# A change to a kernel

A Trainium2 kernel in raw Bass. Each change is traced through the code before it is run; then its result is given, and at the end why.

## The inputs

From the reference program:

~~~python
D_MODEL = 2048
BATCH = 1
SEQ = 256
DEPTH = 1
N_HEADS = 16
QK_NOPE_DIM = 128
QK_ROPE_DIM = 64
QK_HEAD_DIM = QK_NOPE_DIM + QK_ROPE_DIM
V_HEAD_DIM = 128
Q_LORA_RANK = 512
KV_LORA_RANK = 512
ROPE_THETA = 10000.0
Q_BLOCK = 128
POOL_WINDOWS = (2, 4, 8, 16)
POOL_GROUPS = 4
POOL_GROUP_DIM = D_MODEL // 8
POOL_WIDTH = POOL_GROUPS * POOL_GROUP_DIM
N_BRANCHES = 2
D_FF = (8 * D_MODEL + 3 * 256 - 1) // (3 * 256) * 256
EPS = 1e-6
IN_SPLITS = (Q_LORA_RANK, KV_LORA_RANK, QK_ROPE_DIM, POOL_WIDTH, N_BRANCHES * D_MODEL)
D_IN = sum(IN_SPLITS)
CHUNK = 64
SB_HEADS = 8
SB_HEAD_DIM = 128
SB_WIDTH = SB_HEADS * SB_HEAD_DIM
SGU_GROUPS = 8
SGU_GROUP_DIM = 128
SGU_WIDTH = SGU_GROUPS * SGU_GROUP_DIM
SGU_LEN = 128
D_FF_2 = 4 * D_MODEL
IN_COLS = 3 * SB_WIDTH + 2 * SGU_WIDTH + 2 * D_MODEL
_drawn_inputs = setup_inputs
def setup_inputs(seed=0):
    out = dict(first_inputs(seed))
    for name, value in second_inputs(seed + 1).items():
        if name != "x":
            out[name + "_2"] = value
    return out
def setup_inputs(seed=0):
    import zlib
    import numpy as np
    out = dict(_drawn_inputs(seed))
    spreads = {}
    factors = {'attn_norm_g': 4.413,
     'b_gate': 8.0,
     'q_a_norm_g': 8.0,
     'kv_a_norm_g': 8.0,
     'q_norm_g': 8.0,
     'k_norm_g': 8.0,
     'pool_scale': 14.532,
     'ffn_norm_g': 12.816,
     'g_q_2': 200.0,
     'g_k_2': 200.0,
     'sgu_ln_g_2': 38.384,
     'sgu_ln_b_2': 200.0,
     'b_spatial_2': 31.616,
     'g_mix_2': 5.24,
     'g_ff_2': 8.0}
    for name, (base, spread) in spreads.items():
        noise = np.random.default_rng([zlib.crc32(name.encode()), seed]).standard_normal(out[name].shape)
        drawn = base * np.exp(spread * noise) if base else spread * noise
        out[name] = __import__('jax').numpy.asarray(drawn.astype(out[name].dtype))
    for name, factor in factors.items():
        out[name] = (out[name] * factor).astype(out[name].dtype)
    return out
~~~

## The kernel

This version passes the check below. Parts that the changes do not touch are left out, as marked.

~~~python
import numpy as np
import concourse.bass as bass
from concourse import mybir
F32 = mybir.dt.float32
F32R = mybir.dt.float32r
I32 = mybir.dt.int32
ALU = mybir.AluOpType
ACT = mybir.ActivationFunctionType
AX = mybir.AxisListType
P = 128
TOK = 2
S = TOK * P
D = 2048
KC = D // P
N = 512
# ... lines 16 to 39 left out
SPLIT = 4
# ... lines 41 to 56 left out
PLAN = [
# ... lines 58 to 64 left out
    ("ffn_first", 1, [FULL, FULL]),
# ... lines 66 to 71 left out
    ("out2", 1, [FULL] * 4),
    ("ffn2_first", 1, [FULL]),
# ... lines 74 to 76 left out
class At:
    def __init__(self, name, i=0):
        gran = panel = 0
        for stage, turns, panels in PLAN:
            sizes = [k // 2 for k, _ in panels]
            if stage == name:
                break
            gran += turns * sum(sizes)
            panel += turns * len(panels)
        self.i, self.panels = i, panels
        self.gran0, self.panel0 = gran, panel
        self.starts = [sum(sizes[:p]) for p in range(len(sizes) + 1)]
        self.per = self.starts[-1]
        assert turns == 1 or self.per % (2 * RAW) == 0
    def gran(self, p, k=0):
        return self.i * self.per + (self.gran0 + self.starts[p] + k)
    def slot(self, p, k=0):
        return (self.gran0 + self.starts[p] + k) % SPLIT
    def raw_slot(self, p, k=0):
        return (self.gran0 + self.starts[p] + k) // 2 % RAW
    def loads(self, p, k=0):
        return self.i * (16 * self.per // (2 * RAW)) + 16 * ((self.gran0 + self.starts[p] + k) // (2 * RAW) + 1)
    def end(self, p):
        return self.gran(p, self.panels[p][0] // 2)
    def panel(self, p):
        return self.i * len(self.panels) + (self.panel0 + p)
    def pair(self, p):
        return (self.panel0 + p) % 2
def two_blocks(nc, x, positions, attn_norm_g, w_in, b_gate, q_a_norm_g, w_q_b, kv_a_norm_g, w_kv_b,
# ... lines 106 to 117 left out
    lhs_hi = place("lhs_hi", [P, KC, S], F32R)
    lhs_lo = place("lhs_lo", [P, KC, S], F32R)
    raw = place("raw", [P, RAW, 4, N])
    w_hi = place("w_hi", [P, SPLIT, 2, N], F32R)
    w_lo = place("w_lo", [P, SPLIT, 2, N], F32R)
    mix = place("mix", [P, TOK, 2 * D])
# ... lines 124 to 138 left out
    def part(start, *shape):
        size = int(np.prod(shape))
        ap = arena[:, start:start + size]
        if len(shape) == 2:
            return ap.rearrange("p (a b) -> p a b", a=shape[0])
        if len(shape) == 3:
            return ap.rearrange("p (a b c) -> p a b c", a=shape[0], b=shape[1])
        return ap
    gain = part(0, D)
    pool_a = part(2048, 4, 384)
    gain_cq = part(3584, N)
    gain_ckv = part(4096, N)
    junk = part(4608, N)
    q_rows = part(0, TOK, 2, QK)
    k_rows = part(768, TOK, 2, QK)
    v_rows = part(1536, TOK, 2, VDIM)
    q_tn = part(2048, 2, S)
    k_tn = part(2560, 2, S)
    p_t = part(2048, 2, 384)
    q_tr = part(3072, 2, S)
    k_tr = part(3584, 2, S)
    gate_tmp = part(3072, TOK, N)
    probs = part(4096, 2, 384)
    squares = part(4096, TOK, 2, QK)
    rope_a = part(4096, TOK, 2, ROPE)
    rope_b = part(4352, TOK, 2, ROPE)
    gain_q = part(5120, QK)
    gain_k = part(5312, QK)
    bias = part(5504, N)
    act_f = part(2048, TOK, N)
# ... lines 169 to 174 stand in the diff
    z_neg = part(0, 384)
    z_pos = part(384, 384)
    z_abs = part(768, 384)
    att = part(1152, 384)
    k_head = part(1536, S)
    v_head = part(1792, TOK, P)
    gain_qk = mix[:, 0, D:2 * D]
    qk_rows = mix[:, 1, D:D + 1024].rearrange("p (a b) -> p a b", a=TOK)
    qk_sq = mix[:, 1, D + 1024:2 * D].rearrange("p (a b) -> p a b", a=TOK)
    ln_g, ln_b = mix[:, 0, 0:SGU], mix[:, 0, SGU:2 * SGU]
    ws_raw = mix[:, 1, 0:1024].rearrange("p (g j) -> p g j", g=GROUPS)
    ws_t = mix[:, 1, 1024:2048].rearrange("p (g i) -> p g i", g=GROUPS)
    w_grp = act_t[:, 8:16, :].rearrange("p (g c) d -> p g c d", g=4)
    gain_rows = act_t[0:KC, 0, 0:P]
    cq_rows = mix[:, :, D:D + N]
    ckv_rows = mix[:, :, D + N:D + 2 * N]
    u_rows = mix[:, :, D + 2 * N:2 * D]
    ident = con[:, C_ID:C_ID + P]
    causal = con[:, C_CAUSAL:C_CAUSAL + 384]
    after = con[:, C_AFTER:C_AFTER + P]
# ... lines 195 to 209 left out
    sem = nc.alloc_semaphore
# ... lines 211 to 213 left out
    gran_used = sem("gran_used")
# ... lines 215 to 229 left out
    turned = sem("turned")
    lhs_hi_ready = sem("lhs_hi_ready")
    lhs_ready = sem("lhs_ready")
# ... lines 233 to 240 left out
    mix_ones = sem("mix_ones")
    kr_sq = sem("kr_sq")
    gate_in = sem("gate_in")
    gate_out = sem("gate_out")
    q_sq = sem("q_sq")
    kv_sq = sem("kv_sq")
    qk_done = sem("qk_done")
    qk_turned = sem("qk_turned")
    qk_copied = sem("qk_copied")
    scored = sem("scored")
    max_ready = sem("max_ready")
    exp_done = sem("exp_done")
    p_ready = sem("p_ready")
    p_turned = sem("p_turned")
    p_copied = sem("p_copied")
    av_done = sem("av_done")
# ... lines 257 to 262 stand in the diff
    hid_hi_ready = sem("hid_hi_ready")
    hid_lo_ready = sem("hid_lo_ready")
    qk2_sq = sem("qk2_sq")
    qk2_ready = sem("qk2_ready")
    qk2_turned = sem("qk2_turned")
    qk2_copied = sem("qk2_copied")
    gelu_done = sem("gelu_done")
    ln_done = sem("ln_done")
    ws_turned = sem("ws_turned")
    ws_ready = sem("ws_ready")
    sgu_mm = sem("sgu_mm")
    sgu_rows = sem("sgu_rows")
    sgu_turned = sem("sgu_turned")
    keys_copied = sem("keys_copied")
    values_copied = sem("values_copied")
    z_done = sem("z_done")
# ... lines 279 to 286 left out
    def hid_rows(low, c0):
        return low[:, c0:c0 + 4, :].rearrange("p c (t a i) -> p (c t) a i", t=TOK, a=4)
# ... lines 289 to 291 left out
    with block:
        @block.sync
        def _(sp):
            def load(at, p, w, col, row0=0, groups=None):
                kch, n = at.panels[p]
                for g in range(kch // 4) if groups is None else groups:
                    k = 2 * g
                    sp.wait_ge(lo_ready, at.gran(p, k) + 2)
# ... lines 300 to 306 left out
            for b in range(4):
# ... lines 308 to 312 left out
                load(at, 0, w1, COL_POOL, groups=[b])
            for p, col in enumerate((COL_POOL + N, COL_KR, 0, COL_KV)):
                load(at, p + 1, w1, col)
            with sp.Fori(0, 2) as i:
# ... lines 317 to 323 left out
            with sp.Fori(0, (PAIRS - 2) // 2) as i:
# ... lines 325 to 336 left out
            at = At("ffn_first")
# ... lines 338 to 344 left out
            with sp.Fori(0, NB1 - 2) as i:
# ... lines 346 to 352 left out
            with sp.Fori(0, 2) as i:
# ... lines 354 to 359 left out
            with sp.Fori(0, 4) as i:
                load(At("mix2", i), 0, w_ob_2[0], i * N)
                load(At("mix2", i), 1, w_oa_2[0], i * N)
            for p in range(4):
                load(At("out2"), p, w_out_2[0], p * N)
            load(At("ffn2_first"), 0, w_ff1_2[0], 0)
# ... lines 366 to 369 left out
            with sp.Fori(0, NB2 - 2) as i:
# ... lines 371 to 381 left out
        def _(pool):
# ... lines 383 to 394 left out
            to_all(gain_ckv, kv_a_norm_g[0], "cq")
            pool.dma_start(pool_a, pool_mats).then_inc(loaded["pool"], 16)
            pool.dma_start(w_grp, w_pool_grp[0].rearrange("g (c p) d -> p g c d", p=P)
                           ).then_inc(loaded["pool"], 16)
            pool.wait_ge(low_turned, 4)
            nc.gpsimd.memset(mix[:, :, D:2 * D], 1.0).then_inc(mix_ones, 1)
            to_all(bias, b_gate[0, 0:N], "bias")
            with pool.Fori(1, PAIRS) as u:
                pool.wait_ge(bias_used, u)
                to_all(bias, b_gate[0, bass.ds(u * N, N)], "bias")
            def move_hid(b, first=False):
                pool.wait_ge(hid_flipped, b + 1)
                if not first:
                    pool.wait_ge(hid_lo_ready, b)
                pool.sem_inc(hid_moving, 1)
                for f in range(4):
# ... lines 411 to 418 stand in the diff
            pool.wait_ge(side_go, 2)
            to_all(gain, g_mix_2[0], "gain")
            to_all(gain_qk[:, 0:SB], g_q_2[0].rearrange("h d -> (h d)"), "qk2")
            to_all(gain_qk[:, SB:2 * SB], g_k_2[0].rearrange("h d -> (h d)"), "qk2")
            pool.wait_ge(side_go, 3)
            to_all(ln_g, sgu_ln_g_2[0], "ln")
            to_all(ln_b, sgu_ln_b_2[0], "ln")
# ... lines 426 to 431 stand in the diff
        def _(act):
            def hi(at, p, k0, k1, after_panel=None):
                for k in range(k0, k1):
                    width = at.panels[p][1] if after_panel is None else after_panel
                    act.wait_ge(raw_loaded[at.raw_slot(p, k)], at.loads(p, k))
                    act.wait_ge(gran_used, at.gran(p, k) + 1)
                    h = (at.gran0 + at.starts[p] + k) % 2
                    nc.scalar.activation(w_hi[:, at.slot(p, k), :, 0:width],
                                         raw[:, at.raw_slot(p, k), 2 * h:2 * h + 2, 0:width],
                                         ACT.Copy).then_inc(hi_ready, 1)
            def panel_done(at, p):
                act.wait_ge(gran_used, at.end(p) + SPLIT)
            def root(n_before, dst, src):
                act.wait_ge(ms_ready, n_before + 1)
                nc.scalar.activation(dst, src, ACT.Sqrt).then_inc(rms_ready, 1)
            def squares_of(b, at=None, p=None):
                if at is not None:
                    act.wait_ge(evac_done, at.panel(p) + 1 + EVAC_CREDIT)
                for t in range(TOK):
                    nc.scalar.activation(mix[:, 1, 2 * D - N:2 * D], xres[:, t, b * N:(b + 1) * N],
                                         ACT.Square, accum_out=x_ss[:, t, b:b + 1])
                    act.drain()
                if b == 3:
                    act.sem_inc(sumsq, 1)
# ... lines 456 to 462 stand in the diff
                nc.scalar.activation(lhs_hi[:, 4 * kq:4 * kq + 4, t * P:(t + 1) * P],
                                     aux[:, p % 4, :].rearrange("p (c t) -> p c t", c=4),
                                     ACT.Copy).then_inc(lhs_hi_ready, 1)
            def pieces(r, kq, free=None):
                piece(r, 2 * kq, free)
                piece(r, 2 * kq + 1, free)
            def scaled_pieces(kq):
                for p in (2 * kq, 2 * kq + 1):
                    t = p % 2
                    act.wait_ge(scaled, p + 1)
# ... lines 473 to 486 stand in the diff
                pieces(r, 3, at.gran(p, 8) + SPLIT)
                hi(nxt, 0, 6, 8)
            act.sem_inc(gran_used, SPLIT)
            at = At("in")
            for b in range(4):
                scaled_pieces(b)
                hi(at, 0, 2 * b, 2 * b + 2)
                if b:
                    act.wait_ge(x_loaded[b - 1], 16)
                    squares_of(b - 1)
            act.wait_ge(x_loaded[3], 16)
            squares_of(3)
            hi(at, 1, 0, 2)
            x_norm(0)
            hi(at, 1, 2, 8)
            act.wait_ge(angles, 1)
# ... lines 503 to 513 left out
            for p in range(2, 5):
# ... lines 515 to 526 left out
                if p == 4:
                    for b in range(4):
                        act.wait_ge(pool_mm, b + 1)
                        nc.scalar.activation(act_t[:, 2 * b:2 * b + 2, :],
                                             aux[:, b, :].rearrange("p (c t) -> p c t", c=2), ACT.Copy)
                    act.drain().then_inc(pool_out, 1)
            nxt = At("pool")
            hi(nxt, 0, 0, 4)
            for j in range(8):
                act.wait_ge(pool_mm, 4 + j // 2 + 1)
                act.wait_ge(loaded["cols"], 32)
                nc.scalar.activation(low_hi[:, j, :], aux[:, j // 2, (j % 2) * S:(j % 2 + 1) * S], ACT.Copy,
# ... lines 539 to 541 left out
            with act.Fori(0, 2) as i:
# ... lines 543 to 545 left out
            def turned_low():
                for q in range(4):
                    act.wait_ge(low_turned, q + 1)
                    c0, t = 4 * (q // 2), q % 2
                    nc.scalar.activation(low_hi[:, c0:c0 + 4, t * P:(t + 1) * P],
                                         aux[:, q, :].rearrange("p (c t) -> p c t", c=4),
                                         ACT.Copy).then_inc(low_hi_ready, 1)
            def attend_a(u):
                root(u + 2, inv, inv)
            def attend_b(u):
                act.wait_ge(qk_turned, u)
                nc.scalar.activation(q_tn, aux[:, 0, :].rearrange("p (h t) -> p h t", h=2), ACT.Copy)
                nc.scalar.activation(k_tn, aux[:, 1, :].rearrange("p (h t) -> p h t", h=2), ACT.Copy)
                nc.scalar.activation(q_tr[0:ROPE], aux[0:ROPE, 2, :].rearrange("p (h t) -> p h t", h=2),
                                     ACT.Copy)
                nc.scalar.activation(k_tr[0:ROPE], aux[0:ROPE, 3, :].rearrange("p (h t) -> p h t", h=2),
                                     ACT.Copy)
# ... lines 563 to 572 left out
            def attend_d(u):
                act.wait_ge(p_turned, u)
                nc.scalar.activation(p_t, aux[:, 2:4, 0:384], ACT.Copy).then_inc(p_copied, 1)
            def attend_e(u):
                act.wait_ge(av_done, u)
                nc.scalar.activation(act_t[:, bass.ds(u * 2 - 2, 2), :],
                                     aux[:, 0, :].rearrange("p (h t) -> p h t", h=2), ACT.Copy
# ... lines 580 to 584 left out
            def rows_kv(at, p, u):
# ... lines 586 to 589 left out
                nc.scalar.activation(v_rows, kv[:, :, :, NOPE:NOPE + VDIM], ACT.Copy)
# ... lines 591 to 621 left out
            with act.Fori(0, (PAIRS - 2) // 2) as i:
# ... lines 623 to 639 left out
            bridge(1, at, 5, At("out"))
            at, nxt = At("out"), At("ffn_first")
# ... lines 642 to 646 left out
            bridge(2, at, 3, nxt, lambda: squares_of(2, at, 2))
            squares_of(3, at, 3)
            def hid_turn(b, c0=0):
                act.wait_ge(hid_moved, b * 256 + 256)
                nc.scalar.activation(hid_rows(low_hi, c0), hid_t.rearrange("p a n i -> p n a i"),
                                     ACT.Copy).then_inc(hid_hi_ready, 1)
# ... lines 653 to 659 left out
            at = At("ffn_first")
# ... lines 661 to 678 left out
            with act.Fori(0, NB1 - 2) as i:
                block(At("ffn", i), i)
            at, nxt = At("ffn_last"), At("in2")
# ... lines 682 to 684 left out
            pieces(3, 0)
            hi(at, 6, 8, 10)
            squares_of(1, at, 7)
            pieces(3, 1)
            hi(at, 6, 10, 12)
            squares_of(2, at, 8)
            pieces(3, 2)
            hi(nxt, 0, 4, 6)
            squares_of(3, at, 9)
            pieces(3, 3)
            hi(nxt, 0, 6, 8)
            at = At("in2")
            def values2(at, p):
                panel_done(at, p)
                for t in range(TOK):
                    nc.scalar.activation(vb[:, t, (p - 8) * N:(p - 7) * N], pairs[at.pair(p)][:, t, :],
                                         ACT.Copy, scale=x_inv[:, t:t + 1])
                act.drain().then_inc(gelu_done, 1)
            def next_key(head):
                nc.scalar.activation(k_head, qk_t[:, bass.ds(head + 8, 1), :].rearrange("p a t -> p (a t)"),
                                     ACT.Copy)
# ... lines 706 to 709 left out
            for p in range(1, 10):
                panel_done(at, p - 1)
                src = pairs[at.pair(p - 1)]
                if p <= 4:
# ... lines 714 to 721 left out
                    for t in range(TOK):
                        act.wait_ge(qk2_turned, 2 * p + t - 1)
                        nc.scalar.activation(qk_t[:, 4 * p - 4:4 * p, t * P:(t + 1) * P],
                                             aux[:, t, :].rearrange("p (c t) -> p c t", c=4),
                                             ACT.Copy).then_inc(qk2_copied, 1)
                    hi(at, p, 10, 12)
                elif p <= 8:
# ... lines 729 to 733 left out
                    if p == 6:
                        act.wait_ge(ws_turned, 1)
                        for b in range(2):
                            nc.scalar.activation(ws_t[:, 4 * b:4 * b + 4, :],
                                                 aux[:, b, :].rearrange("p (g i) -> p g i", g=4), ACT.Copy)
# ... lines 739 to 741 left out
                else:
                    values2(at, 8)
                    hi(at, 9, 4, 6)
                    for b in range(4):
                        act.wait_ge(sgu_turned, b + 1)
                        nc.scalar.activation(act_t[:, 2 * b:2 * b + 2, :],
                                             aux[:, b, :].rearrange("p (c t) -> p c t", c=2), ACT.Copy)
# ... lines 749 to 751 left out
            def head2(at, p, head, last=False):
# ... lines 753 to 758 left out
                nc.scalar.activation(v_head, vb[:, :, bass.ds(head * P, P)], ACT.Copy)
# ... lines 760 to 766 left out
                if last:
                    for kq in range(3):
                        act.wait_ge(gran_used, at.gran(p, 2 * kq + 2) + SPLIT)
# ... lines 770 to 775 left out
                for t in range(TOK):
                    nc.scalar.activation(mix[:, t, bass.ds(head * N, N)], pairs[at.pair(p)][:, t, :],
# ... lines 778 to 780 left out
                nc.scalar.activation(act_t[:, bass.ds(head + 8, 1), :].rearrange("p a t -> p (a t)"),
                                     aux[:, 2, 0:S], ACT.Copy)
                act.drain().then_inc(av_stored, 1)
            with act.Fori(0, SB_HEADS // 2 - 1) as i:
# ... lines 785 to 790 left out
            with act.Fori(1, 3) as i:
                hi(At("mix2", i), 0, 4, 12)
            bridge(4, At("mix2", 3), 0, At("out2"))
            at, nxt = At("out2"), At("ffn2_first")
# ... lines 795 to 799 left out
            bridge(5, at, 3, nxt, lambda: squares_of(2, at, 2))
            squares_of(3, at, 3)
            at = At("ffn2_first")
# ... lines 803 to 817 left out
            with act.Fori(0, NB2 - 2) as i:
# ... lines 819 to 823 left out
        def _(dve):
            v = nc.vector
            def lo(at, p, k0, k1, width=None):
                for k in range(k0, k1):
                    n = at.panels[p][1] if width is None else width
                    h = (at.gran0 + at.starts[p] + k) % 2
                    dve.wait_ge(hi_ready, at.gran(p, k) + 1)
                    v.tensor_tensor(w_lo[:, at.slot(p, k), :, 0:n],
                                    raw[:, at.raw_slot(p, k), 2 * h:2 * h + 2, 0:n],
                                    w_hi[:, at.slot(p, k), :, 0:n].bitcast(F32),
                                    ALU.subtract).then_inc(lo_ready, 1)
            def panel_done(at, p):
                dve.wait_ge(gran_used, at.end(p) + SPLIT)
            def inverse_root(n_roots, dst, src, count, between=None):
                v.tensor_scalar(dst, src, 1.0 / count, EPS, ALU.mult, ALU.add).then_inc(ms_ready, 1)
                if between is not None:
                    between()
# ... lines 841 to 848 left out
                dve.sem_inc(x_inv_ready, 1)
            def gained(b):
                c = slice(b * N, (b + 1) * N)
                v.tensor_tensor(mix[:, :, c], xres[:, :, c],
                                gain[:, c].unsqueeze(1).broadcast_to([P, TOK, N]), ALU.mult
                                ).then_inc(rows_ready, 2)
            def pieces(n_hi, kq):
                for p in (2 * kq, 2 * kq + 1):
                    dst = slice(p % 2 * P, (p % 2 + 1) * P)
                    dve.wait_ge(lhs_hi_ready, n_hi + p + 1)
                    v.tensor_tensor(lhs_lo[:, 4 * kq:4 * kq + 4, dst],
                                    aux[:, p % 4, :].rearrange("p (c t) -> p c t", c=4),
                                    lhs_hi[:, 4 * kq:4 * kq + 4, dst].bitcast(F32),
                                    ALU.subtract).then_inc(lhs_ready, 1)
            def refill(n_hi, kq):
                dve.wait_ge(lhs_hi_ready, n_hi + kq + 1)
# ... lines 865 to 880 stand in the diff
                lo(nxt, 0, 6, 8)
            def rope(dst, src, tmp_a, tmp_b, heads):
                def table(t):
                    return t if heads is None else t.unsqueeze(2).broadcast_to([P, TOK, heads, ROPE])
                def halves(ap):
                    if heads is None:
                        return ap[:, :, 0:HALF], ap[:, :, HALF:ROPE]
                    return ap[:, :, :, 0:HALF], ap[:, :, :, HALF:ROPE]
                c, s = table(cosd[:]), table(sind[:])
                v.tensor_tensor(tmp_a, src, c, ALU.mult)
                v.tensor_tensor(halves(tmp_b)[0], halves(src)[1], halves(s)[0], ALU.mult)
                v.tensor_tensor(halves(tmp_b)[1], halves(src)[0], halves(s)[1], ALU.mult)
                dve.drain()
                v.tensor_tensor(dst, tmp_a, tmp_b, ALU.add)
                dve.drain()
            def rope_angles():
# ... lines 897 to 931 left out
            for b in range(4):
                for p in (2 * b, 2 * b + 1):
                    dve.wait_ge(turned, p + 1)
                    v.tensor_tensor(mix[:, p % 2, b * N:(b + 1) * N].rearrange("p (c t) -> p c t", c=4),
# ... lines 936 to 938 left out
                for p in (2 * b, 2 * b + 1):
                    t = p % 2
                    dve.wait_ge(lhs_hi_ready, p + 1)
                    v.tensor_tensor(lhs_lo[:, 4 * b:4 * b + 4, t * P:(t + 1) * P],
                                    mix[:, t, b * N:(b + 1) * N].rearrange("p (c t) -> p c t", c=4),
                                    lhs_hi[:, 4 * b:4 * b + 4, t * P:(t + 1) * P].bitcast(F32),
                                    ALU.subtract).then_inc(lhs_ready, 1)
# ... lines 946 to 986 left out
            nxt = At("pool")
            lo(nxt, 0, 0, 4)
            for j in range(8):
                dve.wait_ge(low_hi_ready, j // 2 * 2 + 2)
                v.scalar_tensor_tensor(low_lo[:, j, :], aux[:, j // 2, (j % 2) * S:(j % 2 + 1) * S],
                                       cols[:, j:j + 1], low_hi[:, j, :].bitcast(F32),
                                       ALU.mult, ALU.subtract).then_inc(low_ready, 1)
# ... lines 994 to 996 left out
            with dve.Fori(0, 2) as i:
                at = At("pool", i)
                for p in range(2):
                    lo(at, p, 4, 8)
                    panel_done(at, p)
                    v.tensor_copy(mix[:, :, bass.ds(i * (2 * N) + p * N, N)], pairs[at.pair(p)][:]
                                  ).then_inc(evac_done, 1)
            def turned_low():
                for q in range(4):
                    dve.wait_ge(low_hi_ready, 8 + q + 1)
                    c0, t = 4 * (q // 2), q % 2
                    v.tensor_tensor(low_lo[:, c0:c0 + 4, t * P:(t + 1) * P],
                                    aux[:, q, :].rearrange("p (c t) -> p c t", c=4),
                                    low_hi[:, c0:c0 + 4, t * P:(t + 1) * P].bitcast(F32),
                                    ALU.subtract).then_inc(low_ready, 1)
# ... lines 1012 to 1047 left out
            def sub(at, p, u, has_last, last=False):
# ... lines 1049 to 1078 left out
                m = mix[:, :, bass.ds(u * N, N)]
# ... lines 1080 to 1094 left out
            with dve.Fori(0, (PAIRS - 2) // 2) as i:
# ... lines 1096 to 1098 left out
            def add_branch(pair, col):
                a = mix[:, :, bass.ds(col + D, N)]
                m = mix[:, :, bass.ds(col, N)]
# ... lines 1102 to 1104 left out
                dve.drain().then_inc(rows_ready, 2)
            def add_x(at, p, col, pair=None):
                panel_done(at, p)
                xs = xres[:, :, col:col + N]
                ps = pairs[at.pair(p) if pair is None else pair][:]
                v.tensor_tensor(xs, xs, ps, ALU.add)
                dve.drain().then_inc(evac_done, 1)
            at = At("attn_o")
            attend_a(PAIRS)
            attend_b(PAIRS)
            lo(at, 0, 4, 10)
            attend_c(PAIRS)
            lo(at, 0, 10, 14)
            dve.sem_inc(evac_done, 2)
            dve.wait_ge(av_stored, PAIRS)
            refill(8, 3)
            dve.sem_inc(side_go, 1)
# ... lines 1122 to 1151 stand in the diff
                                hid_rows(low_hi, c0).bitcast(F32), ALU.subtract).then_inc(hid_lo_ready, 1)
            def flip_hid(b):
                if b is not None:
                    dve.wait_ge(hid_moved, b * 256)
                v.transpose(hid_x.rearrange("p f n i -> p n f i"),
                            hid.rearrange("p t (c d) -> p c t d", c=4)).then_inc(hid_flipped, 1)
            def silu_gate(at, p, b):
                dve.wait_ge(act_ready, b + 1)
                for t in range(TOK):
                    v.scalar_tensor_tensor(hid[:, t, :], pairs[at.pair(p)][:, t, :], x_inv[:, t:t + 1],
                                           act_f[:, t, :], ALU.mult, ALU.mult)
                dve.drain().then_inc(evac_done, 1)
            def times_up(at, p, b):
                panel_done(at, p)
                for t in range(TOK):
                    v.scalar_tensor_tensor(hid[:, t, :], pairs[at.pair(p)][:, t, :], x_inv[:, t:t + 1],
# ... lines 1168 to 1173 left out
            at = At("ffn_first")
# ... lines 1175 to 1194 left out
            with dve.Fori(0, NB1 - 2) as i:
                block(At("ffn", i), i)
            at, nxt = At("ffn_last"), At("in2")
            block(at, NB1 - 2, True)
            dve.wait_ge(loaded["gain"], 32)
            for j in range(4):
# ... lines 1201 to 1203 left out
                if j:
                    pieces(28, j - 1)
            lo(nxt, 0, 4, 6)
            pieces(28, 3)
            lo(nxt, 0, 6, 8)
# ... lines 1209 to 1252 left out
            for t in range(TOK):
                v.tensor_scalar(vs[:, t, :], vs[:, t, :], ln_mv[:, 2 * t:2 * t + 1], ln_inv[:, t:t + 1],
                                ALU.subtract, ALU.mult)
# ... lines 1256 to 1280 left out
            def head2(at, p, head, last=False):
# ... lines 1282 to 1288 left out
                v.tensor_tensor(z_neg, z_neg, z_abs, ALU.subtract)
# ... lines 1290 to 1295 left out
                v.tensor_tensor(z_neg, z_neg, aux[:, 1, 0:384], ALU.subtract).then_inc(log_a, 1)
# ... lines 1297 to 1309 left out
            with dve.Fori(0, SB_HEADS // 2 - 1) as i:
                for p in range(2):
                    head2(At("gates2", i), p, i * 2 + p)
            for p in range(2):
                head2(At("gates2_last"), p, SB_HEADS - 2 + p, p == 1)
            at = At("mix2")
            dve.wait_ge(av_stored, 2 * PAIRS)
            def mix_turn(at, i):
                m = mix[:, :, bass.ds(i * N, N)]
                panel_done(at, 0)
                v.tensor_tensor(m, m, pairs[at.pair(0)][:], ALU.mult)
                dve.drain().then_inc(evac_done, 1)
            dve.sem_inc(side_go, 1)
            refill(36, 3)
            lo(at, 0, 4, 8)
            mix_turn(at, 0)
# ... lines 1326 to 1344 stand in the diff
                for t in range(TOK):
                    v.scalar_tensor_tensor(hid[:, t, :], src[:, t, :], x_inv[:, t:t + 1], act_f[:, t, :],
                                           ALU.mult, ALU.mult)
                dve.drain().then_inc(evac_done, 1)
                dve.sem_inc(hid_ready, 1)
                flip_hid(b)
            lo(at, 0, 8, 12)
            x_norm(5, 18)
            relu_square(at, NB1, pairs[at.pair(0)][:])
            def block2(at, i, last=False):
                lo(at, 0, 4, 8)
                lo(at, 1, 0, 2)
                hid_turn(i + NB1)
                lo(at, 1, 2, 4)
                relu_square(at, i + (NB1 + 1), third)
                for j in range(4):
# ... lines 1361 to 1364 left out
            with dve.Fori(0, NB2 - 2) as i:
# ... lines 1366 to 1373 left out
        def _(pe):
            def group(at, p, g, left, c0, ps, start, stop):
                kch, n = at.panels[p]
                hi_t, lo_t = left
                for h in range(2):
                    k = 2 * g + h
                    pe.wait_ge(lo_ready, at.gran(p, k) + 1 + LO_CREDIT)
# ... lines 1381 to 1391 left out
                    mm.then_inc(gran_used, 1)
            def bank_free(at, p):
                pe.wait_ge(evac_done, at.panel(p) - 1 + EVAC_CREDIT)
            def gemm(at, p, left, c0=0, groups=None, ps=None, start=True, stop=True):
                ps = pairs[at.pair(p)] if ps is None else ps
                kch = at.panels[p][0]
                groups = range(kch // 4) if groups is None else groups
                if groups[0] == 0:
                    bank_free(at, p)
                for g in groups:
                    group(at, p, g, left, c0, ps, start, stop)
            wide, low = (lhs_hi, lhs_lo), (low_hi, low_lo)
            def turn(dst, src):
                return nc.tensor.transpose(dst, src, ident[0:src.shape[0], :])
            def pieces(r, f, kq):
                pe.wait_ge(rows_ready, 8 * r + 2 * kq + 2)
                for p in (2 * kq, 2 * kq + 1):
                    if p >= 4:
                        pe.wait_ge(lhs_ready, 8 * f + p - 3)
                    for c in range(4):
                        ins = turn(aux[:, p % 4, c * P:(c + 1) * P],
                                   mix[:, p % 2, (4 * kq + c) * P:(4 * kq + c + 1) * P])
                    ins.then_inc(turned, 1)
            def gemm_after(at, f, left, c0=0, r=None, ps=None):
                for g in range(4):
                    pe.wait_ge(lhs_ready, 8 * f + 2 * g + 2)
# ... lines 1418 to 1428 stand in the diff
                    if p == 3:
                        pe.wait_ge(gain_t_ready, 1)
                    if p >= 4:
                        pe.wait_ge(scaled, p - 3)
                    for c in range(4):
                        ins = turn(aux[:, p % 4, c * P:(c + 1) * P],
                                   xres[:, p % 2, (4 * kq + c) * P:(4 * kq + c + 1) * P])
                    ins.then_inc(turned, 1)
            pe.wait_ge(ident_loaded, 16)
            pe.wait_ge(loaded["gain_rows"], 16)
            nc.tensor.transpose(aux[:, 3, 0:KC], gain_rows, ident[0:KC, 0:KC]).then_inc(gain_turned, 1)
            at = At("in")
            x_pieces(0)
            for g in range(4):
                if g < 3:
                    x_pieces(g + 1)
                pe.wait_ge(lhs_ready, 2 * g + 2)
                gemm(at, 0, wide, groups=[g])
            for p in range(1, 4):
                gemm(at, p, wide)
# ... lines 1449 to 1458 left out
            gemm(at, 4, wide)
# ... lines 1460 to 1468 left out
            with pe.Fori(0, 2) as i:
                for p in range(2):
                    for g in range(2):
                        pe.wait_ge(low_ready, 4 * g + 4)
                        gemm(At("pool", i), p, low, groups=[g])
# ... lines 1474 to 1515 left out
            def sub(at, p, u, has_last):
                gemm(at, p, wide, groups=[0, 1])
# ... lines 1518 to 1521 left out
                gemm(at, p, wide, groups=[2])
                if has_last:
                    score(u)
                gemm(at, p, wide, groups=[3])
# ... lines 1526 to 1529 left out
                gemm(at, p + 1, low)
                if has_last:
                    values(u)
                gemm(at, p + 2, low, 4)
            sub(At("heads_first"), 0, 0, False)
            with pe.Fori(0, (PAIRS - 2) // 2) as i:
                for s in range(2):
                    sub(At("heads", i), 3 * s, i * 2 + (1 + s), True)
            sub(At("heads_last"), 0, PAIRS - 1, True)
            at = At("attn_o")
            pe.wait_ge(lhs_ready, 10)
            gemm(at, 0, wide, groups=[0], stop=False)
            pe.wait_ge(lhs_ready, 12)
            gemm(at, 0, wide, groups=[1], stop=False)
            turn_qk(PAIRS)
            pe.wait_ge(lhs_ready, 14)
            gemm(at, 0, wide, groups=[2], stop=False)
            score(PAIRS)
            gemm(at, 1, wide, groups=[0], stop=False)
            turn_p(PAIRS)
            gemm(at, 1, wide, groups=[1], stop=False)
            values(PAIRS)
            gemm(at, 1, wide, groups=[2], stop=False)
            pe.wait_ge(lhs_ready, 16)
# ... lines 1554 to 1565 stand in the diff
            def block(at, i, last=False):
                gemm(at, 0, wide)
                gemm(at, 1, wide)
                pe.wait_ge(hid_lo_ready, i + 1)
                for j in range(4):
                    gemm(at, 2 + j, low)
            with pe.Fori(0, NB1 - 2) as i:
                block(At("ffn", i), i)
            at = At("ffn_last")
            block(at, NB1 - 2, True)
            pe.wait_ge(hid_lo_ready, NB1)
            for j in range(4):
                gemm(at, 6 + j, low, 4)
                if j:
                    pieces(3, 4, j - 1)
            at = At("in2")
            gemm_after(at, 4, wide, 0, 3)
# ... lines 1583 to 1611 left out
            for p in range(1, 10):
                gemm(at, p, wide, groups=[0])
# ... lines 1614 to 1617 left out
                gemm(at, p, wide, groups=[1, 2])
# ... lines 1619 to 1622 left out
                gemm(at, p, wide, groups=[3])
            def head2(at, p, head):
# ... lines 1625 to 1630 left out
                gemm(at, p, wide, groups=[0, 1])
# ... lines 1632 to 1635 left out
                gemm(at, p, wide, groups=[2, 3])
# ... lines 1637 to 1640 left out
                                 ).then_inc(av_done, 1)
            with pe.Fori(0, SB_HEADS // 2 - 1) as i:
                for p in range(2):
                    head2(At("gates2", i), p, i * 2 + p)
            for p in range(2):
                head2(At("gates2_last"), p, SB_HEADS - 2 + p)
            at = At("mix2")
            for g in range(2):
                pe.wait_ge(lhs_ready, 8 * 5 + 2 * g + 2)
                gemm(at, 0, wide, 0, [g])
            for g in range(2):
                pe.wait_ge(lhs_ready, 8 * 5 + 2 * g + 6)
                gemm(at, 1, wide, 8, [g])
            with pe.Fori(1, 3) as i:
                gemm(At("mix2", i), 0, wide)
                gemm(At("mix2", i), 1, wide, 8)
# ... lines 1657 to 1669 stand in the diff
                gemm(at, 0, wide, ps=third)
                pe.wait_ge(hid_lo_ready, i + (NB1 + 1))
                for j in range(4):
                    gemm(at, 1 + j, low, ps=pairs[j % 2])
            with pe.Fori(0, NB2 - 2) as i:
                block2(At("ffn2", i), i)
            at = At("ffn2_last")
            block2(at, NB2 - 2, True)
            pe.wait_ge(hid_lo_ready, NB1 + NB2)
            for j in range(4):
                gemm(at, 5 + j, low, 4, ps=pairs[j % 2])
_INS = ["x", "positions", "attn_norm_g", "w_in", "b_gate", "q_a_norm_g", "w_q_b", "kv_a_norm_g",
        "w_kv_b", "q_norm_g", "k_norm_g", "w_attn_o", "w_pool_grp", "pool_scale", "w_pool_o", "w_out",
        "ffn_norm_g", "w_ffn_gate", "w_ffn_up", "w_ffn_down", "g_mix_2", "w_in_2", "g_q_2", "g_k_2",
        "sgu_ln_g_2", "sgu_ln_b_2", "w_spatial_2", "b_spatial_2", "w_oa_2", "w_ob_2", "w_out_2",
        "g_ff_2", "w_ff1_2", "w_ff2_2"]
# ... lines 1686 to 1700 left out
        lo = np.maximum(dst + 1 - w, 0)
# ... lines 1702 to 1719 left out
~~~

## The check

Each version is built for the chip and then run in the instruction-level simulator with its race detector on. The run must end, and the outputs must be finite and agree with the reference within bounds. A version can fail by a data race, a semaphore race, a deadlock, NaN or inf, wrong values, a read of memory that it has not written, or a refusal by the build. The simulator fills memory that was never written with NaN and refuses most reads of bytes that still belong to an earlier tile. The race detector takes semaphore waits and drains, with what follows from them, as order. Queue order serves between TensorE's matmuls and transposes, except in the row-tile case below; on another engine it does not order a compute instruction's write after an earlier compute instruction's read, whatever the distance. It also counts as data races, when nothing orders them, two engines on one PSUM bank and 32-partition quadrant, reads included; two matmuls from different row tiles of one tiling mode into one bank and quadrant; and two Pool instructions in which different Q7 cores both read or both write the same 16 partitions, the cores being counted from each operand's start partition. A wait on an engine's compute instruction covers its earlier compute instructions. Most reads of SBUF or PSUM bytes last written under another tensor's name are refused, padding included.

## Change 1, to the kernel above

~~~diff
--- before.py
+++ after.py
@@ -169,6 +169,9 @@
     hid = part(3072, TOK, N)
     hid_x = part(4096, 4, 4 * TOK, 32)
     hid_t = part(5120, 4, 4 * TOK, 32)
+    turn_x = [hid_x, part(2048, 4, 4 * TOK, 32)]
+    turn_t = [hid_t, part(3072, 4, 4 * TOK, 32)]
+    BLOCKS = [(r, f, kq) for r, f in ((1, 2), (2, 3), (4, 6), (5, 7)) for kq in range(3)]
     vs = part(0, TOK, SGU)
     us = part(2048, TOK, SGU)
     vb = part(4096, TOK, SB)
@@ -257,6 +260,8 @@
     av_stored = sem("av_stored")
     act_ready = sem("act_ready")
     hid_ready = sem("hid_ready")
+    row_flipped = sem("row_flipped")
+    row_moved = [sem(f"row_moved{i}") for i in range(2)]
     hid_flipped = sem("hid_flipped")
     hid_moving = sem("hid_moving")
     hid_moved = sem("hid_moved")
@@ -411,8 +416,19 @@
                     for a in range(4):
                         pool.dma_start(hid_t[f * 32:(f + 1) * 32, a], hid_x[a * 32:(a + 1) * 32, f]
                                        ).then_inc(hid_moved, 16)
+            def move_rows(n):
+                pool.wait_ge(row_flipped, n + 1)
+                if n >= 2:
+                    r, f, kq = BLOCKS[n - 2]
+                    pool.wait_ge(lhs_ready, 8 * f + 2 * kq + 2)
+                for f in range(4):
+                    for a in range(4):
+                        pool.dma_start(turn_t[n % 2][f * 32:(f + 1) * 32, a],
+                                       turn_x[n % 2][a * 32:(a + 1) * 32, f]).then_inc(row_moved[n % 2], 16)
             pool.wait_ge(side_go, 1)
             to_all(gain, ffn_norm_g[0], "gain")
+            for n in range(6):
+                move_rows(n)
             move_hid(0, True)
             with pool.Fori(1, NB1) as b:
                 move_hid(b)
@@ -426,6 +442,8 @@
             pool.dma_start(ws_raw, w_spatial_2[0].rearrange("g i j -> i g j")).then_inc(loaded["ln"], 16)
             pool.wait_ge(side_go, 4)
             to_all(gain, g_ff_2[0], "gain")
+            for n in range(6, 12):
+                move_rows(n)
             with pool.Fori(NB1, NB1 + NB2) as b:
                 move_hid(b)
         @block.scalar
@@ -456,7 +474,7 @@
             def x_norm(n_roots):
                 root(n_roots, x_inv, x_inv)
             def piece(r, p, free=None):
-                act.wait_ge(turned, 8 * r + p + 1)
+                act.wait_ge(turned, {1: 3, 2: 5, 3: 13, 4: 15, 5: 17}[r] + p)
                 if free is not None:
                     act.wait_ge(gran_used, free)
                 kq, t = p // 2, p % 2
@@ -473,14 +491,21 @@
                     nc.scalar.activation(lhs_hi[:, 4 * kq:4 * kq + 4, t * P:(t + 1) * P],
                                          mix[:, t, kq * N:(kq + 1) * N].rearrange("p (c t) -> p c t", c=4),
                                          ACT.Copy).then_inc(lhs_hi_ready, 1)
+            def moved_block(n, kq, free):
+                act.wait_ge(row_moved[n % 2], 256 * (n // 2) + 256)
+                act.wait_ge(gran_used, free)
+                nc.scalar.activation(hid_rows(lhs_hi, 4 * kq), turn_t[n % 2].rearrange("p a n i -> p n a i"),
+                                     ACT.Copy).then_inc(lhs_hi_ready, 2)
             def refill(kq):
                 nc.scalar.activation(lhs_hi[:, 4 * kq:4 * kq + 4, :], act_t[:, 4 * kq:4 * kq + 4, :],
                                      ACT.Copy).then_inc(lhs_hi_ready, 1)
             def bridge(r, at, p, nxt, between=None):
-                for kq in range(3):
+                n = BLOCKS.index((r, {1: 2, 2: 3, 4: 6, 5: 7}[r], 0))
+                for kq in range(2):
                     hi(at, p, 4 + 2 * kq, 6 + 2 * kq)
-                    pieces(r, kq, at.gran(p, 2 * kq + 2) + SPLIT)
-                hi(at, p, 10, 12)
+                    moved_block(n + kq, kq, at.gran(p, 2 * kq + 2) + SPLIT)
+                hi(at, p, 8, 12)
+                moved_block(n + 2, 2, at.gran(p, 6) + SPLIT)
                 if between is not None:
                     between()
                 hi(nxt, 0, 4, 6)
@@ -865,16 +890,26 @@
                 c = slice(4 * kq, 4 * kq + 4)
                 v.tensor_tensor(lhs_lo[:, c, :], act_t[:, c, :], lhs_hi[:, c, :].bitcast(F32),
                                 ALU.subtract).then_inc(lhs_ready, 2)
-            def bridge(n_hi, at, p, nxt, last_rows, between=None):
+            def flip_rows(n):
+                if n >= 2:
+                    dve.wait_ge(row_moved[n % 2], 256 * (n // 2))
+                kq = BLOCKS[n][2]
+                v.transpose(turn_x[n % 2].rearrange("p f n i -> p n f i"),
+                            mix[:, :, kq * N:(kq + 1) * N].rearrange("p t (c d) -> p c t d", c=4)
+                            ).then_inc(row_flipped, 1)
+            def moved_block(n_hi, n, kq):
+                dve.wait_ge(lhs_hi_ready, n_hi + 2 * kq + 2)
+                v.tensor_tensor(hid_rows(lhs_lo, 4 * kq), turn_t[n % 2].rearrange("p a n i -> p n a i"),
+                                hid_rows(lhs_hi, 4 * kq).bitcast(F32), ALU.subtract).then_inc(lhs_ready, 2)
+            def bridge(n_hi, n, at, p, nxt, last_rows, between=None):
                 lo(at, p, 4, 6)
-                pieces(n_hi, 0)
+                moved_block(n_hi, n, 0)
                 lo(at, p, 6, 8)
                 if between is not None:
                     between()
-                pieces(n_hi, 1)
-                lo(at, p, 8, 10)
-                pieces(n_hi, 2)
-                lo(at, p, 10, 12)
+                moved_block(n_hi, n + 1, 1)
+                lo(at, p, 8, 12)
+                moved_block(n_hi, n + 2, 2)
                 last_rows()
                 lo(nxt, 0, 4, 6)
                 pieces(n_hi, 3)
@@ -1122,30 +1157,37 @@
             lo(at, 0, 14, 18)
             panel_done(at, 2)
             add_branch(at.pair(2), 0)
+            flip_rows(0)
             lo(at, 0, 18, 20)
             panel_done(at, 3)
             add_branch(at.pair(3), N)
+            flip_rows(1)
             lo(at, 0, 20, 28)
             panel_done(at, 4)
             add_branch(at.pair(4), 2 * N)
+            flip_rows(2)
             def last_branch():
                 panel_done(at, 5)
                 add_branch(at.pair(5), 3 * N)
-            bridge(12, at, 5, At("out"), last_branch)
-            def out_panels(at, nxt, n_hi, n_gains):
+            bridge(12, 0, at, 5, At("out"), last_branch)
+            def out_panels(at, nxt, n_hi, n, n_gains):
                 lo(at, 0, 8, 12)
                 add_x(at, 0, 0)
                 dve.wait_ge(loaded["gain"], 16 * n_gains)
                 gained(0)
+                dve.drain()
+                flip_rows(n)
                 for p in range(1, 3):
                     lo(at, p, 4, 12)
                     add_x(at, p, p * N)
                     gained(p)
+                    dve.drain()
+                    flip_rows(n + p)
                 def last_block():
                     add_x(at, 3, 3 * N)
                     gained(3)
-                bridge(n_hi, at, 3, nxt, last_block)
-            out_panels(At("out"), At("ffn_first"), 20, 1)
+                bridge(n_hi, n, at, 3, nxt, last_block)
+            out_panels(At("out"), At("ffn_first"), 20, 3, 1)
             def hid_turn(b, c0=0):
                 dve.wait_ge(hid_hi_ready, b + 1)
                 v.tensor_tensor(hid_rows(low_lo, c0), hid_t.rearrange("p a n i -> p n a i"),
@@ -1326,19 +1368,21 @@
             lo(at, 0, 8, 12)
             panel_done(at, 1)
             add_branch(at.pair(1), 0)
-            with dve.Fori(1, 3) as i:
+            flip_rows(6)
+            for i in range(1, 3):
                 at = At("mix2", i)
                 lo(at, 0, 4, 8)
                 mix_turn(at, i)
                 lo(at, 0, 8, 12)
                 panel_done(at, 1)
                 add_branch(at.pair(1), i * N)
+                flip_rows(6 + i)
             at = At("mix2", 3)
             def last_mix():
                 panel_done(at, 1)
                 add_branch(at.pair(1), 3 * N)
-            bridge(40, at, 0, At("out2"), last_mix, lambda: mix_turn(at, 3))
-            out_panels(At("out2"), At("ffn2_first"), 48, 3)
+            bridge(40, 6, at, 0, At("out2"), last_mix, lambda: mix_turn(at, 3))
+            out_panels(At("out2"), At("ffn2_first"), 48, 9, 3)
             at = At("ffn2_first")
             def relu_square(at, b, src):
                 dve.wait_ge(act_ready, b + 1)
@@ -1418,11 +1462,6 @@
                     gemm(at, 0, left, c0, [g], ps)
                     if g == 1:
                         pieces(r, f, 3)
-            def last_panel(at, p, r, f):
-                for g in range(4):
-                    gemm(at, p, wide, groups=[g])
-                    if g < 3:
-                        pieces(r, f, g)
             def x_pieces(kq):
                 pe.wait_ge(x_loaded[kq], 16)
                 for p in (2 * kq, 2 * kq + 1):
@@ -1554,12 +1593,11 @@
             for p in range(2):
                 gemm(at, 2 + p, wide, KC - 4, start=False)
             gemm(at, 4, wide)
-            last_panel(at, 5, 1, 2)
+            gemm(at, 5, wide)
             at = At("out")
             gemm_after(at, 2, wide, 0, 1)
-            for p in range(1, 3):
+            for p in range(1, 4):
                 gemm(at, p, wide)
-            last_panel(at, 3, 2, 3)
             at = At("ffn_first")
             gemm_after(at, 3, wide, 0, 2)
             gemm(at, 1, wide)
@@ -1657,13 +1695,10 @@
             at = At("mix2", 3)
             for kq in range(4):
                 gemm(at, kq // 2, wide, kq // 2 * 8, [kq % 2])
-                if kq < 3:
-                    pieces(4, 6, kq)
             at = At("out2")
             gemm_after(at, 6, wide, 0, 4)
-            for p in range(1, 3):
+            for p in range(1, 4):
                 gemm(at, p, wide)
-            last_panel(at, 3, 5, 7)
             at = At("ffn2_first")
             gemm_after(at, 7, wide, 0, 5)
             def block2(at, i, last=False):
~~~

### Trace

**Step 1, the diff by hunk.**
- Arena views: `turn_x[1]` = `part(2048, ...)` and `turn_t[1]` = `part(3072, ...)`, 1024 columns each. Entry 0 of each pair is `hid_x` (4096..5119) or `hid_t` (5120..6143). `BLOCKS` has 12 entries.
- New semaphores `row_flipped` and `row_moved[0..1]`.
- Pool: `move_rows(0..5)` before `move_hid(0, True)`, and 6..11 after the `g_ff_2` gain.
- ScalarE: new thresholds on `turned`; `moved_block`; `bridge` reordered.
- VectorE: `flip_rows`, `moved_block`, `bridge` reordered; flips after `add_branch` and `gained`; the `mix2` Fori becomes a Python loop.
- TensorE: `last_panel` and three `pieces` calls go, so only kq = 3 is still turned on TensorE for r = 1, 2, 4, 5.

**Step 2, the `turned` counts.** Round 0 still gives 8. For r = 1 only p = 6, 7 remain, reaching 9 and 10; ScalarE waits 3+6 = 9 and 10. r = 2 gives 11, 12 against 5+6 = 11. r = 3 is whole, 13..20, against 13+p. r = 4 gives 21, 22 against 15+6. r = 5 gives 23, 24 against 17+6. All agree.

**Step 3, `lhs_hi_ready` and `lhs_ready`.** Eight x pieces and four refills put the first at 12. ScalarE's `moved_block` adds 2 each time (14, 16, 18), matching VectorE's `n_hi + 2 * kq + 2`; the last two pieces give 19 and 20. The bases 20, 28, 36, 40, 48 follow. `lhs_ready` rises by 2 per block: for f = 2, 18, 20, 22, then 23, 24. `gemm_after` waits 8f+2g+2, and the remaining `pieces` wait 8f+3 and 8f+4, both met once block 1 is split.

**Step 4, is the layout right?** The 32x32 transpose gives `turn_x[a*32+j, f, (c t), i]` = `mix[a*32+i, t, c*128+f*32+j]`. The copy takes partition block a, slice f, to partition block f, slice a. So `turn_t[d, a, (c t), i]` is row a*32+i, column c*128+d. `hid_rows(lhs_hi, 4*kq)` views the destination as `p (c t) a i`, and (c t) merges with step 128. This is the mapping that `hid` already uses, on a tensor whose last dimension is also S. Partitions are named by dim 0 in every copy. The values land in the right places.

**Step 5, `row_moved` counts.** Sixteen DMAs of 16 make 256. n = 0, 2, 4 reach 256, 512, 768 on entry 0; ScalarE waits `256 * (n // 2) + 256`. `flip_rows(2)` waits 256, `flip_rows(6)` 768, `flip_rows(11)` 1280 on entry 1 (n = 1, 3, 5, 7, 9). Could a later block's increments fill an earlier wait, the hazard the Trainium skill's DMA page describes for a shared semaphore? Block n+2 is issued only after `row_flipped`, which comes after VectorE's wait for block n's full count, and after `lhs_ready` for block n, which follows ScalarE's wait. No increments mix.

**Step 6, overwriting the staging.** `turn_x[n%2]` is rewritten after the wait on block n-2's DMAs. `turn_t[n%2]` is rewritten after `pool.wait_ge(lhs_ready, 8 * f + 2 * kq + 2)` for `BLOCKS[n - 2]`: n = 2 waits 18, n = 5 waits 26, n = 8 waits 50, n = 11 waits 58. That subtract ran after ScalarE's read through `lhs_hi_ready`, so both readers are covered.

**Step 7, arena aliases at first use.** Flip 0 hits `probs`; the DMAs hit `bias`, `q_tr`, `k_tr`; flip 1 hits `p_t`. VectorE passed `av_stored` at PAIRS, following the last values matmul and ScalarE's copy, before these; Pool follows through `row_flipped`. At n = 6 the bytes were `vb` and `us`. ScalarE copies `vb` to `v_head` before its drain bumps `av_stored`, and VectorE waits 2 * PAIRS. The last readers of `us` lie in lines left out, but in the earlier `in2` stage.

**Step 8, aliases after the last block.** `act_f` covers `turn_x[1]`: ScalarE waited for block 5's (11's) DMAs in `moved_block`. `hid` covers `turn_t[1]`: VectorE's own earlier read lies before the drain in `add_x(at, 3, ...)`. `flip_hid` over `hid_x` follows block 4's DMAs through `lhs_hi_ready`. `move_hid` waits `hid_flipped` before touching `hid_t`. Each reuse is ordered.

**Step 9, same-engine accesses to `mix`.** Does `flip_rows` read rows still in the pipe? `add_branch` ends in `dve.drain()`, and `gained` is now followed by `dve.drain()`. The reverse, `gained(0)` writing columns that flip 0 read, has drains between, such as that in `add_x`.

**Step 10, do the bridges stall?** Granules 0..3 of panel 5 are ready, so TensorE frees 0 and 1, which releases ScalarE's `moved_block(0)`. VectorE then does lo 6..7, and ScalarE's block 1 needs four granules consumed, available after lo 4..5. hi 8..11 needs granules up to 7 consumed, whose lo precedes VectorE's block 1. Block 2 needs Pool's `lhs_ready` >= 18, given by VectorE's block 0; flip 2 came before the bridge. TensorE's next panel needs 18 and lo 8..9, both before `last_rows`, and `rows_ready` 16 only after g = 1.

In `out_panels`, flip 5 needs block 3 moved, which needs only `lhs_ready` 20. Pool issues the gain DMA before `move_rows`, so the wait for gain is met. For `mix2` turn 3, `mix_turn` waits panel 0's four granules, whose lo came earlier. No cycle appears.

**Step 11, the removed turns.** With p = 0..5 gone, aux banks 0 and 1 lose a writer. Banks 2 and 3 are rewritten for r = 1 after `lhs_ready` 19, following `av_stored`; for r = 2 after 27, following r = 1's subtracts at 24. For r = 3, `gemm_after` has already waited 32.

**Step 12, operands and unrolling.** `flip_rows` has the rank of `flip_hid`, with a larger t step. `moved_block`'s SBUF inputs all start at partition 0. Python ints in `bass.ds` and `At` already occur in `mix_turn(at, 0)`.

**Step 13, weighing.** No fault is found. The riskiest new access is Pool's overwrite of `turn_t[n % 2]` two blocks later, closed by its `lhs_ready` wait. What remains open is the unseen users of arena columns 2048..4095 around `in2`. The forecast is a pass.

Verdict before the run: it passes the check (chance of passing: 83 in 100).

### Result

The version passed the check. It also gave the right result on a Trainium2 chip.

## Why change 1 passed

A near version failed with a semaphore race:

~~~text
SemaphoreRace: DVE (I-4295) waits for semaphore $165 row_moved >= 256, which can be met by Pool (I-905) (incremented it to 16), Pool (I-906) (incremented it to 32), Pool (I-907) (incremented it to 48), Pool (I-908) (incremented it to 64), Pool (I-909) (incremented it to 80), Pool (I-910) (incremented it to 96), Pool (I-911) (incremented it to 112), Pool (I-912) (incremented it to 128), Pool (I-913) (incremented it to 144), Pool (I-914) (incremented it to 160), Pool (I-915) (incremented it to 176), Pool (I-916) (incremented it to 192), Pool (I-917) (incremented it to 208), Pool (I-918) (incremented it to 224), Pool (I-919) (incremented it to 240), Pool (I-920) (incremented it to 256) and also [cut]
~~~

From that version to this one:

~~~diff
--- before.py
+++ after.py
@@ -262,5 +262,5 @@
     hid_ready = sem("hid_ready")
     row_flipped = sem("row_flipped")
-    row_moved = sem("row_moved")
+    row_moved = [sem(f"row_moved{i}") for i in range(2)]
     hid_flipped = sem("hid_flipped")
     hid_moving = sem("hid_moving")
@@ -425,5 +425,5 @@
                     for a in range(4):
                         pool.dma_start(turn_t[n % 2][f * 32:(f + 1) * 32, a],
-                                       turn_x[n % 2][a * 32:(a + 1) * 32, f]).then_inc(row_moved, 16)
+                                       turn_x[n % 2][a * 32:(a + 1) * 32, f]).then_inc(row_moved[n % 2], 16)
             pool.wait_ge(side_go, 1)
             to_all(gain, ffn_norm_g[0], "gain")
@@ -493,5 +493,5 @@
                                          ACT.Copy).then_inc(lhs_hi_ready, 1)
             def moved_block(n, kq, free):
-                act.wait_ge(row_moved, 256 * n + 256)
+                act.wait_ge(row_moved[n % 2], 256 * (n // 2) + 256)
                 act.wait_ge(gran_used, free)
                 nc.scalar.activation(hid_rows(lhs_hi, 4 * kq), turn_t[n % 2].rearrange("p a n i -> p n a i"),
@@ -893,5 +893,5 @@
             def flip_rows(n):
                 if n >= 2:
-                    dve.wait_ge(row_moved, 256 * n - 256)
+                    dve.wait_ge(row_moved[n % 2], 256 * (n // 2))
                 kq = BLOCKS[n][2]
                 v.transpose(turn_x[n % 2].rearrange("p f n i -> p n f i"),
~~~

The easiest place to break is the count of moved blocks, because Pool issues block 1 with no wait for block 0. `move_rows` waits on `lhs_ready` only under `if n >= 2`, so both blocks' DMAs can be in flight together.

The near version counted both on one `row_moved`, and `flip_rows` waited `256 * n - 256`. For n = 2 that is 256, meant for block 0's 16 DMAs. Block 1's increments could also help fill it, so 256 did not mean that block 0 had left `turn_x[0]`. The message names a DVE wait for `row_moved >= 256` met by sixteen Pool instructions, "and also" others that are cut. That wait is `flip_rows(2)`, the only VectorE wait on `row_moved` for 256 in the printed lines, and the cut ones are likely block 1's DMAs.

The passing version increments `row_moved[n % 2]`. Block 2 is the next user of entry 0; Pool issues it after `row_flipped` reaches 3, which follows VectorE's wait for 256 there. ScalarE's wait for block 0 is covered by `lhs_ready` 18, since VectorE's subtract waits on that copy. No two blocks of one semaphore are then in flight together.

The rule is the Trainium skill's DMA page, one semaphore per in-flight slot; the check itself reports an increment that a wait did not count when it is ordered neither after that wait nor after the increments that the wait counted.

The trace in hindsight. The forecast was right. Step 5 decided it: it asked whether a later block's increments could fill an earlier wait and closed that with the per-parity order, which is the fault of the near version. Its counts (256, 512, 768 and 1280) recount correctly, as do 18, 26, 50 and 58 in step 6.

Step 10 is false in "needs only `lhs_ready` 20": `move_rows(3)` also waits for `row_flipped` 4, which flip 3 has already given, so no cycle follows.

Step 7 rested on left-out lines for the last readers of `us`. The simulator pass settles that doubt for its detector; the chip's right result is separate evidence.

To carry over. When a change double-buffers DMA blocks, check whether two blocks can be in flight on one semaphore while a wait counts only one of them; if so, give each slot its own, and check that the slot's next DMAs are ordered after every wait on its earlier count, or after the increments that the wait counted.
